# Wider first matmul in the 256-token pieces of the last layer's projections, merge and second FFN

A Trainium2 kernel in raw Bass, reviewed for correctness before it was run.

## The reference

~~~python
import math
import jax, jax.numpy as jnp
from jax import lax
import numpy as np
D_MODEL = 1024
BATCH = 1
SEQ = 256
DEPTH = 2
GRID_W = 64
CTX_LEN = 256
N_HEADS = 8
N_KV_HEADS = 2
HEAD_DIM = 64
GROUP = N_HEADS // N_KV_HEADS
ATTN_W = N_HEADS * HEAD_DIM
KV_W = N_KV_HEADS * HEAD_DIM
CONV_W = D_MODEL // 2
CONV_K = 3
WINDOW = 128
BLOCK = 128
D_FF = 2816
ROPE_THETA = 10000.0
EPS = 1e-6
N_MOD = 9
NEG_INF = -1e30
PROJ_SIZES = (ATTN_W, KV_W, KV_W, CONV_W, CONV_W, CONV_W, D_MODEL, D_MODEL)
PROJ_W = ATTN_W + 2 * KV_W + 3 * CONV_W + 2 * D_MODEL
kernel_name = 'hybrid_dit_gqa_sink_shortconv_macaron'
def _split_points(sizes):
    return [int(s) for s in np.cumsum(sizes)[:-1]]
def rmsnorm(x, w):
    xf = x.astype(jnp.float32)
    y = xf * lax.rsqrt(jnp.mean(xf * xf, axis=-1, keepdims=True) + EPS)
    return (y * w.astype(jnp.float32)).astype(x.dtype)
def modulate(h, shift, scale):
    return h * (1 + scale) + shift
def swiglu(h, wi, wo):
    a, g = jnp.split(h @ wi, 2, axis=-1)
    return (jax.nn.silu(g) * a) @ wo
def axial_rope_tables(n_rows):
    row = jnp.broadcast_to(jnp.arange(n_rows)[:, None], (n_rows, GRID_W)).reshape(-1)
    col = jnp.broadcast_to(jnp.arange(GRID_W)[None, :], (n_rows, GRID_W)).reshape(-1)
    n_freq = HEAD_DIM // 4
    inv = ROPE_THETA ** (-jnp.arange(n_freq, dtype=jnp.float32) / n_freq)
    ang_r = row.astype(jnp.float32)[:, None] * inv
    ang_c = col.astype(jnp.float32)[:, None] * inv
    return (jnp.cos(ang_r)[:, None, :], jnp.sin(ang_r)[:, None, :],
            jnp.cos(ang_c)[:, None, :], jnp.sin(ang_c)[:, None, :])
def _rot_half(y, cos, sin):
    y1, y2 = jnp.split(y, 2, axis=-1)
    return jnp.concatenate([y1 * cos - y2 * sin, y2 * cos + y1 * sin], axis=-1)
def apply_axial_rope(t, tables):
    cos_r, sin_r, cos_c, sin_c = tables
    tr, tc = jnp.split(t.astype(jnp.float32), 2, axis=-1)
    out = jnp.concatenate([_rot_half(tr, cos_r, sin_r), _rot_half(tc, cos_c, sin_c)], axis=-1)
    return out.astype(t.dtype)
def _sink_logits(sink, lead_shape, n_q):
    s = sink.astype(jnp.float32).reshape(N_KV_HEADS, GROUP)[:, :, None, None]
    return jnp.broadcast_to(s, tuple(lead_shape) + (N_KV_HEADS, GROUP, n_q, 1))
def windowed_attention_with_context(q, k, v, kc, vc, sink):
    B, S = q.shape[0], q.shape[1]
    nb = S // BLOCK
    L = kc.shape[1]
    scale = HEAD_DIM ** -0.5
    qb = q.reshape(B, nb, BLOCK, N_KV_HEADS, GROUP, HEAD_DIM)
    pad = ((0, 0), (BLOCK, BLOCK), (0, 0), (0, 0))
    kp = jnp.pad(k, pad).reshape(B, nb + 2, BLOCK, N_KV_HEADS, HEAD_DIM)
    vp = jnp.pad(v, pad).reshape(B, nb + 2, BLOCK, N_KV_HEADS, HEAD_DIM)
    kw = jnp.concatenate([kp[:, :-2], kp[:, 1:-1], kp[:, 2:]], axis=2)
    vw = jnp.concatenate([vp[:, :-2], vp[:, 1:-1], vp[:, 2:]], axis=2)
    s_loc = jnp.einsum('bnqkgd,bnjkd->bnkgqj', qb, kw, preferred_element_type=jnp.float32) * scale
    s_ctx = jnp.einsum('bnqkgd,bjkd->bnkgqj', qb, kc, preferred_element_type=jnp.float32) * scale
    blk = jnp.arange(nb)[:, None, None]
    qpos = blk * BLOCK + jnp.arange(BLOCK)[None, :, None]
    kpos = (blk - 1) * BLOCK + jnp.arange(3 * BLOCK)[None, None, :]
    valid = (jnp.abs(kpos - qpos) <= WINDOW) & (kpos >= 0) & (kpos < S)
    s_loc = jnp.where(valid[None, :, None, None], s_loc, NEG_INF)
    logits = jnp.concatenate([s_ctx, s_loc, _sink_logits(sink, (B, nb), BLOCK)], axis=-1)
    p = jax.nn.softmax(logits, axis=-1).astype(v.dtype)
    p_ctx, p_loc = p[..., :L], p[..., L:L + 3 * BLOCK]
    o = (jnp.einsum('bnkgqj,bjkd->bnqkgd', p_ctx, vc)
         + jnp.einsum('bnkgqj,bnjkd->bnqkgd', p_loc, vw))
    return o.reshape(B, S, ATTN_W)
def context_attention(qc, kc, vc, sink):
    B, L = qc.shape[0], qc.shape[1]
    qg = qc.reshape(B, L, N_KV_HEADS, GROUP, HEAD_DIM)
    s = jnp.einsum('bqkgd,bjkd->bkgqj', qg, kc, preferred_element_type=jnp.float32) * (HEAD_DIM ** -0.5)
    logits = jnp.concatenate([s, _sink_logits(sink, (B,), L)], axis=-1)
    p = jax.nn.softmax(logits, axis=-1)[..., :L].astype(vc.dtype)
    return jnp.einsum('bkgqj,bjkd->bqkgd', p, vc).reshape(B, L, ATTN_W)
def short_conv(u, w):
    up = jnp.pad(u, ((0, 0), (1, 1), (0, 0)))
    return up[:, :-2] * w[0] + up[:, 1:-1] * w[1] + up[:, 2:] * w[2]
def gated_merge(o_attn, y_conv, ga, gb, w_oa, w_ob, w_out):
    m = jax.nn.sigmoid(ga) * (o_attn @ w_oa) + jax.nn.sigmoid(gb) * (y_conv @ w_ob)
    return m @ w_out
def trunk_layer(x, xc, c_act, cc_act, tables, w_ada, b_ada, norm_w, ffn1_wi, ffn1_wo, w_in,
                conv_w, sink, w_oa, w_ob, w_out, ffn2_wi, ffn2_wo, last):
    B, S = x.shape[0], x.shape[1]
    L = xc.shape[1]
    mod = (c_act @ w_ada + b_ada).reshape(B, N_MOD, 1, D_MODEL)
    modc = (cc_act @ w_ada + b_ada).reshape(N_MOD, D_MODEL)
    x = x + 0.5 * mod[:, 2] * swiglu(modulate(rmsnorm(x, norm_w[0]), mod[:, 0], mod[:, 1]), ffn1_wi, ffn1_wo)
    xc = xc + 0.5 * modc[2] * swiglu(modulate(rmsnorm(xc, norm_w[0]), modc[0], modc[1]), ffn1_wi, ffn1_wo)
    splits = _split_points(PROJ_SIZES)
    h = modulate(rmsnorm(x, norm_w[1]), mod[:, 3], mod[:, 4])
    hc = modulate(rmsnorm(xc, norm_w[1]), modc[3], modc[4])
    zq, zk, zv, zb, zc, zu, zga, zgb = jnp.split(h @ w_in, splits, axis=-1)
    if last:
        ck, cv = jnp.split(hc @ w_in[:, ATTN_W:ATTN_W + 2 * KV_W], 2, axis=-1)
    else:
        cq, ck, cv, cb, cc, cu, cga, cgb = jnp.split(hc @ w_in, splits, axis=-1)
    kc = ck.reshape(B, L, N_KV_HEADS, HEAD_DIM)
    vc = cv.reshape(B, L, N_KV_HEADS, HEAD_DIM)
    q = apply_axial_rope(zq.reshape(B, S, N_HEADS, HEAD_DIM), tables)
    k = apply_axial_rope(zk.reshape(B, S, N_KV_HEADS, HEAD_DIM), tables)
    v = zv.reshape(B, S, N_KV_HEADS, HEAD_DIM)
    o_attn = windowed_attention_with_context(q, k, v, kc, vc, sink)
    y_conv = zb * short_conv(zc * zu, conv_w)
    x = x + mod[:, 5] * gated_merge(o_attn, y_conv, zga, zgb, w_oa, w_ob, w_out)
    x = x + 0.5 * mod[:, 8] * swiglu(modulate(rmsnorm(x, norm_w[2]), mod[:, 6], mod[:, 7]), ffn2_wi, ffn2_wo)
    if not last:
        oc_attn = context_attention(cq.reshape(B, L, N_HEADS, HEAD_DIM), kc, vc, sink)
        yc_conv = cb * short_conv(cc * cu, conv_w)
        xc = xc + modc[5] * gated_merge(oc_attn, yc_conv, cga, cgb, w_oa, w_ob, w_out)
        xc = xc + 0.5 * modc[8] * swiglu(modulate(rmsnorm(xc, norm_w[2]), modc[6], modc[7]), ffn2_wi, ffn2_wo)
    return x, xc
def setup_inputs(seed: int = 0) -> dict:
    key = jax.random.key(seed)
    ks = jax.random.split(key, 20)
    def nrm(k, shape, scale):
        return jax.random.normal(k, shape, jnp.float32) * scale
    return {
        'x': nrm(ks[0], (BATCH, SEQ, D_MODEL), 1.0),
        'c': nrm(ks[1], (BATCH, D_MODEL), 1.0),
        'ctx': nrm(ks[2], (BATCH, CTX_LEN, D_MODEL), 1.0),
        'c_ctx': nrm(ks[3], (D_MODEL,), 1.0),
        'w_ada': nrm(ks[4], (DEPTH, D_MODEL, N_MOD * D_MODEL), 0.5 * D_MODEL ** -0.5),
        'b_ada': nrm(ks[5], (DEPTH, N_MOD * D_MODEL), 0.02),
        'norm_w': 1.0 + nrm(ks[6], (DEPTH, 3, D_MODEL), 0.02),
        'ffn1_wi': nrm(ks[7], (DEPTH, D_MODEL, 2 * D_FF), D_MODEL ** -0.5),
        'ffn1_wo': nrm(ks[8], (DEPTH, D_FF, D_MODEL), D_FF ** -0.5),
        'w_in': nrm(ks[9], (DEPTH, D_MODEL, PROJ_W), D_MODEL ** -0.5),
        'conv_w': nrm(ks[10], (DEPTH, CONV_K, CONV_W), CONV_K ** -0.5),
        'sink': nrm(ks[11], (DEPTH, N_HEADS), 0.5),
        'w_oa': nrm(ks[12], (DEPTH, ATTN_W, D_MODEL), ATTN_W ** -0.5),
        'w_ob': nrm(ks[13], (DEPTH, CONV_W, D_MODEL), CONV_W ** -0.5),
        'w_out': nrm(ks[14], (DEPTH, D_MODEL, D_MODEL), D_MODEL ** -0.5),
        'ffn2_wi': nrm(ks[15], (DEPTH, D_MODEL, 2 * D_FF), D_MODEL ** -0.5),
        'ffn2_wo': nrm(ks[16], (DEPTH, D_FF, D_MODEL), D_FF ** -0.5),
        'final_norm_w': 1.0 + nrm(ks[17], (D_MODEL,), 0.02),
    }
def reference(x, c, ctx, c_ctx, w_ada, b_ada, norm_w, ffn1_wi, ffn1_wo, w_in, conv_w, sink,
              w_oa, w_ob, w_out, ffn2_wi, ffn2_wo, final_norm_w):
    ROWS = x.shape[1] // GRID_W
    tables = axial_rope_tables(ROWS)
    c_act = jax.nn.silu(c)
    cc_act = jax.nn.silu(c_ctx)
    xc = ctx
    for i in range(DEPTH):
        x, xc = trunk_layer(x, xc, c_act, cc_act, tables, w_ada[i], b_ada[i], norm_w[i],
                            ffn1_wi[i], ffn1_wo[i], w_in[i], conv_w[i], sink[i],
                            w_oa[i], w_ob[i], w_out[i], ffn2_wi[i], ffn2_wo[i],
                            i == DEPTH - 1)
    return rmsnorm(x, final_norm_w)
_drawn_inputs = setup_inputs
def setup_inputs(seed=0):
    import zlib
    import numpy as np
    out = dict(_drawn_inputs(seed))
    spreads = {}
    factors = {'ctx': 3.357, 'norm_w': 4.582, 'sink': 8.0, 'final_norm_w': 2.88}
    for name, (base, spread) in spreads.items():
        noise = np.random.default_rng([zlib.crc32(name.encode()), seed]).standard_normal(out[name].shape)
        drawn = base * np.exp(spread * noise) if base else spread * noise
        out[name] = __import__('jax').numpy.asarray(drawn.astype(out[name].dtype))
    for name, factor in factors.items():
        out[name] = (out[name] * factor).astype(out[name].dtype)
    return out
~~~

## The kernel before

This version passed the check below.

Parts that the change does not touch are left out, as marked.

~~~python
from contextlib import ExitStack
import numpy as np
import concourse.bass as bass
from concourse import mybir
P = 128
F32 = mybir.dt.float32
F32R = mybir.dt.float32r
ALU = mybir.AluOpType
ACT = mybir.ActivationFunctionType
AX_X = mybir.AxisListType.X
D = 1024
DC = D // P
SEQ = 256
CTX = 256
TOK = SEQ + CTX
DEPTH = 2
NMOD = 9
HEADS, KV_HEADS, HD = 8, 2, 64
ATTN_W, KV_W, CONV_W = HEADS * HD, KV_HEADS * HD, D // 2
CC = CONV_W // P
CONV_K = 3
WINDOW = 128
GRID_W = 64
DFF = 2816
FC = DFF // P
GROUPS = FC // 2
EPS = 1e-6
SCALE = HD ** -0.5
NEG = -1e30
# ... lines 30 to 36 left out
RING = 4
PIECE = 8 * P
V_NORM, V_CONV, V_FIN, V_C = 0, 48, 72, 80
V_BADA = 96
NVEC = V_BADA + DEPTH * NMOD * DC
def shape_constants():
    d = np.arange(P) % HD
    t = np.arange(SEQ)
    pos = np.where((d < HD // 2)[:, None], (t // GRID_W)[None, :], (t % GRID_W)[None, :]).astype(np.float32)
    inv = (np.float32(10000.0) ** (-(d % (HD // 4)).astype(np.float32) / np.float32(HD // 4))).astype(np.float32)
    ang = (pos * inv[:, None]).astype(np.float32)
    rot = np.zeros((P, P))
    for i in range(P):
        if i % (HD // 2) < HD // 4:
            rot[i + HD // 4, i] = -1.0
        else:
            rot[i - HD // 4, i] = 1.0
    q, k = np.arange(P)[:, None], np.arange(P)[None, :]
    return np.concatenate([np.cos(ang), np.sin(ang), rot, np.eye(P), np.full((P, P), 1.0 / D),
                           np.where(k <= q, 0.0, NEG), np.where(k >= q, 0.0, NEG)], axis=1).astype(np.float32)
N_CONST = 2 * SEQ + 5 * P
N_SOON = 2 * SEQ + P
SHORT_AT = 112
LEAD = 16
def span(t):
    at = SHORT_AT if t == SEQ else 0
    return slice(at, at + t)
WI_P, WO_P, OA_P, OB_P, OUT_P = 4 * GROUPS, FC, CC, CC, DC
UNITS = ["kv", "q0", "q1", "c0", "u0", "b0", "c1", "u1", "b1"] + [f"g{i}" for i in range(8)]
PROJ_P = 2 * len(UNITS)
ACT_UNITS = [u for u, k in enumerate(UNITS) if k[0] in "qkcg"]
DVE_UNITS = [u for u, k in enumerate(UNITS) if k[0] in "ub"]
def piece_plan():
    first, n, ways = {}, 0, []
    for l in range(DEPTH):
        for name, count in (("wi1", WI_P), ("wo1", WO_P), ("proj", PROJ_P), ("oa", OA_P), ("ob", OB_P),
                            ("out", OUT_P), ("wi2", WI_P), ("wo2", WO_P)):
            first[name, l] = n
            ways += [4 if name == "proj" and j in (1, 3, 4, 5) else 2 if name == "oa" else 1 for j in range(count)]
            n += count
    at, loaded = [0] * RING, []
    for j, w in enumerate(ways):
        at[j % RING] += 16 * w
        loaded.append(at[j % RING])
    return first, loaded, n
FIRST, LOADED, PIECES = piece_plan()
ADA_BATCHES = ((0, "wi", 2, 4), (0, "wo", 6, 2), (1, "wi", 8, 4), (1, "wo", 12, 2), (2, "wi", 14, 4))
def ada_batch(f, which):
    return next((b for b, (g, w, _, _) in enumerate(ADA_BATCHES) if (g, w) == (f, which)), None)
QUARTERS = 4
# ... lines 87 to 93 left out
PAIRS = 4
def bank_of(m):
    return (m + 4) % 8
def build(nc, x, c, ctx, c_ctx, w_ada, b_ada, norm_w, ffn1_wi, ffn1_wo, w_in, conv_w, sink, w_oa, w_ob, w_out,
          ffn2_wi, ffn2_wo, final_norm_w, consts, out):
    stack = ExitStack()
    with stack:
        def sb(name, shape, dt=F32):
            return stack.enter_context(nc.sbuf_tensor(name, shape, dt))
        def sem(name):
            return stack.enter_context(nc.semaphore(name))
        X = sb("X", [P, DC, TOK])
        with ExitStack() as r:
            r.enter_context(nc.sbuf_tensor("h_lead", [P, LEAD], F32))
            hH = r.enter_context(nc.sbuf_tensor("hH", [P, DC, TOK], F32R))
            hL = r.enter_context(nc.sbuf_tensor("hL", [P, DC, TOK], F32R))
        with ExitStack() as r:
            nearH = r.enter_context(nc.sbuf_tensor("nearH", [P, DC, TOK], F32R))
            nearL = r.enter_context(nc.sbuf_tensor("nearL", [P, DC, TOK], F32R))
# ... lines 113 to 118 left out
        T = sb("T", [P, 4, TOK])
        cst = sb("cst", [P, N_CONST])
        VT = sb("VT", [P, NVEC])
# ... lines 122 to 132 left out
        with ExitStack() as r:
            KD = r.enter_context(nc.sbuf_tensor("KD", [P, 2, 2, TOK], F32R))
        with ExitStack() as r:
            acc = r.enter_context(nc.sbuf_tensor("acc", [P, 2, D], F32))
            with ExitStack() as s:
                GH = s.enter_context(nc.sbuf_tensor("GH", [P, FC, TOK], F32R))
                GL = s.enter_context(nc.sbuf_tensor("GL", [P, FC, TOK], F32R))
            with ExitStack() as s:
                acc2 = s.enter_context(nc.sbuf_tensor("acc2", [P, 2, D], F32))
                late_sums = s.enter_context(nc.sbuf_tensor("late_sums", [P, 2, 2, D // 32], F32))
            with ExitStack() as s:
                s.enter_context(nc.sbuf_tensor("products_front", [P, FC - 6, TOK], F32))
                adaA = s.enter_context(nc.sbuf_tensor("adaA", [P, D], F32))
                rowS = s.enter_context(nc.sbuf_tensor("rowS", [P, TOK], F32))
                adaB = s.enter_context(nc.sbuf_tensor("adaB", [P, D], F32))
                s.enter_context(nc.sbuf_tensor("products_mid", [P, 1 + FC - 4, TOK], F32))
                adaC = s.enter_context(nc.sbuf_tensor("adaC", [P, 2, D], F32))
            with ExitStack() as s:
                s.enter_context(nc.sbuf_tensor("before_squares", [P, 36, TOK], F32))
                sqT = s.enter_context(nc.sbuf_tensor("sqT", [P, 4, TOK], F32))
            with ExitStack() as s:
                def mb(name, shape, dt=F32):
                    return s.enter_context(nc.sbuf_tensor(name, shape, dt))
                QS = mb("QS", [P, HEADS, TOK], F32R)
                V32 = mb("V32", [P, TOK])
                VT32 = mb("VT32", [P, 4, P])
                YH = mb("YH", [P, CC, TOK], F32R)
                YL = mb("YL", [P, CC, TOK], F32R)
                GA = mb("GA", [P, DC, TOK])
                PT = mb("PT", [P, 4, TOK])
                with ExitStack() as s2:
                    GB = s2.enter_context(nc.sbuf_tensor("GB", [P, DC, TOK], F32))
# ... lines 165 to 168 left out
            with ExitStack() as s:
                xin = s.enter_context(nc.sbuf_tensor("xin", [P, 4, D], F32))
                vin = s.enter_context(nc.sbuf_tensor("vin", [P, 3, P], F32))
                ada0a = s.enter_context(nc.sbuf_tensor("ada0a", [P, 4, D], F32))
                s.enter_context(nc.sbuf_tensor("around_rows", [P, 9, P], F32))
                ada0b = s.enter_context(nc.sbuf_tensor("ada0b", [P, 8, D], F32))
            with ExitStack() as s:
                yout = s.enter_context(nc.sbuf_tensor("yout", [P, 2, D], F32))
                weighed = s.enter_context(nc.sbuf_tensor("weighed", [P, DC, SEQ], F32))
        by_pair = QS[:].rearrange("p (b r) t -> p b r t", r=2)
        OH, OL = by_pair[:, :, 0], by_pair[:, :, 1]
        ps = [stack.enter_context(nc.psum_tensor(f"ps{i}", [P, TOK], F32)) for i in range(4)]
        scored = stack.enter_context(nc.psum_tensor("scored", [P, 2, TOK], F32))
        turned = stack.enter_context(nc.psum_tensor("turned", [P, 2, TOK], F32))
# ... lines 183 to 239 left out
        T_AFTER = [TOK, TOK, TOK, TOK, TOK, SEQ, SEQ]
        T_NORM = [TOK, TOK, TOK, TOK, TOK, SEQ, SEQ]
# ... lines 242 to 253 left out
        def h_count(v, m, hf=None):
            hf = halves(T_NORM[v]) - 1 if hf is None else hf
            return DC * norm_half(v, 0) + h_order(v).index((m, hf)) + 1
        def h_of(v):
            return (nearH, nearL) if v == 4 else (hH, hL)
        def own(r):
# ... lines 260 to 303 left out
        BUSY = (1, 4, 6)
        FIN_DVE, FIN_ACT = (0, 1, 2, 3, 5, 6, 7), (4,)
        TURN = (0, 4, 5, 6, 7, 1, 2, 3)
# ... lines 307 to 311 left out
        def _(sp):
# ... lines 313 to 315 left out
            def first_ada(q):
                for kk, dst in enumerate((ada0a[:], ada0b[:, 0:4]) if q < 2 else (ada0b[:, 4:8], xin[:])):
                    for j in range(2):
                        at, col = j * TOK + q % 2 * SEQ, j * D + q * SEQ
                        sp.dma_start(dst[:, :, at:at + SEQ],
                                     w_ada[0].rearrange("(k p) n -> p k n", p=P)[:, 4 * kk:4 * kk + 4, col:col + SEQ]
                                     ).then_inc(ada0_loaded[2 * q + kk], 16)
            first_ada(0)
            def slot_free(n0, j, i=0):
                if isinstance(i, int):
                    wait(sp, lo_done, n0 + j + 4 * i - RING + 1)
                else:
                    sp.wait_ge(lo_done, i * 4 + (n0 + j - RING + 1))
            def load_columns(n0, j, src, kh, col, i=0):
                slot_free(n0, j, i)
                s = (n0 + j) % RING
# ... lines 332 to 363 left out
            for l in range(DEPTH):
# ... lines 365 to 367 left out
                for j in range(18):
                    u, kh = (j % 2, j // 2) if j < 4 else divmod(j, 2)
                    kind = UNITS[u]
                    i = int(kind[1]) if kind != "kv" else 0
                    if kind[0] == "q":
                        n = n0 + j
                        slot_free(n, 0)
                        dst = raw[:, n % RING, :].rearrange("p (k b r d) -> p k b r d", k=4, b=2, r=2)
                        for b in range(2):
                            for r in range(2):
                                col = Q0 + (2 * i + b + 4 * r) * HD
                                sp.dma_start(dst[:, :, b, r, :], wv[:, 4 * kh:4 * kh + 4, col:col + HD]
                                             ).then_inc(loaded[n % RING], 16)
                    else:
                        col = {"k": K0, "b": B0, "c": C0, "u": U0}[kind[0]] + 2 * P * i
                        load_columns(n0 + j, 0, w_in[l], kh, col)
                with sp.Fori(0, 4) as i:
                    for j in range(4):
# ... lines 386 to 434 left out
                        nc.gpsimd.tensor_tensor(squares[m][:, side(hf)], squares[m][:, side(hf)],
                                                squares[k][:, side(hf)], ALU.add).then_inc(sq_four, 1)
            for b in range(4):
                pool.wait_ge(sq_done, 2 * b + 2)
                nc.gpsimd.tensor_tensor(T[:, b, 0:SEQ], T[:, b, 0:SEQ], T[:, b, SEQ:TOK], ALU.add).then_inc(sq_four, 1)
            load_ada(0)
            load_ada(1)
            add_squares(1)
            add_squares(2)
            load_ada(2)
            load_ada(3)
            add_squares(3)
            load_ada(4)
            for v in range(4, 7):
                add_squares(v)
        @block.tensor
        def _(pe):
            mm = nc.tensor.matmul
            def triple(dst, wa, wb, ra, rb, start, stop, group_check=True):
                kw = {} if group_check else {"skip_group_check": True}
                mm(dst, wa, ra, start=start, stop=False, **kw)
                mm(dst, wa, rb, start=False, stop=False, **kw)
                return mm(dst, wb, ra, start=False, stop=stop, **kw)
            def ada_sums(q):
                wait(pe, row_out, q)
                for k in range(DC):
                    if k % 4 == 0:
                        pe.wait_ge(ada0_loaded[2 * q + k // 4], 32)
                    for h in range(2):
                        g = 2 * (k % 2) + h
                        at = h * TOK + q % 2 * SEQ
                        last = mm(ps[5][32 * g:32 * g + 2, 0:SEQ], cact[:, :, k], ada0[8 * (q // 2) + k][:, at:at + SEQ],
                                  start=(k < 2), stop=(k >= DC - 2), skip_group_check=True)
                last.then_inc(ada_used, 1)
            def ada_turn(n):
                pe.wait_ge(row_out, n + 1)
                wait(pe, ada_out, n)
                for q in range(2):
                    last = nc.tensor.transpose(ps[6][:, q * P:(q + 1) * P], rowS[:, q * P:(q + 1) * P], ident)
                last.then_inc(ada_T, 1)
            def ada_spread_out(b):
# ... lines 476 to 481 left out
                for r in range(4):
                    last = mm(ps[6][32 * r:32 * r + 32, 0:2 * DC * count], sel[:],
                              sums.rearrange("p (n r) -> p n r", r=4)[:, :, r], start=True, stop=True, skip_group_check=True)
                last.then_inc(ada_spread, 1)
            def ada_late(b):
                pe.wait_ge(x_ready, x_count(b, DC - 1, 1))
                ada_spread_out(b)
            def opening(n0, v, ts, mids={}, between=None, ahead={}):
                nh = halves(T_NORM[v])
                banks = lambda j: 2 * (j % 2)
                def weights(j, k, b):
                    return slice(k * 2 * P + b * P, k * 2 * P + (b + 1) * P)
                def chunk(js, kk, cols, rows, mid=None, first=None):
                    for j in js:
                        s = (n0 + j) % RING
                        if v == 0 and kk == 0:
                            pe.wait_ge(half_lo, j + 1)
                        if v == 0 and kk in (2, 4):
                            pe.wait_ge(lo_done, j + 1)
                        for b in range(2):
                            w = weights(j, kk % 4, b)
                            mm(ps[banks(j) + b][:, cols], wH[:, s, w], h_of(v)[0][:, kk, rows], start=(kk == 0 and cols.start == 0), stop=False,
                               skip_group_check=True)
                            if v == 0 and b == 1 and j == js[0] and first is not None:
                                first()
                            mm(ps[banks(j) + b][:, cols], wL[:, s, w], h_of(v)[0][:, kk, rows], start=False, stop=False,
                               skip_group_check=True)
                        if v > 0 and j == js[0] and first is not None:
                            first()
                    if mid is not None:
                        mid()
                    pe.wait_ge(h_lo, h_count(v, kk) if cols.stop - cols.start == TOK or kk >= 4 else h_count(v, kk, cols.start // SEQ))
                    for j in js:
                        s = (n0 + j) % RING
                        for b in range(2):
                            last = mm(ps[banks(j) + b][:, cols], wH[:, s, weights(j, kk % 4, b)], h_of(v)[1][:, kk, rows],
                                      start=False, stop=(kk == DC - 1), skip_group_check=True)
                    return last
                if v == 0:
                    for js, kks in (([0, 1], range(4)), ([2, 3], (4, 5)), ([2], (6, 7)), ([3], (6, 7))):
                        for kk in kks:
                            if kk in ahead:
                                ahead[kk]()
                            pe.wait_ge(h_hi, h_count(v, kk))
                            last = chunk(js, kk, slice(0, TOK), slice(0, TOK), first=mids.get(kk))
                        if kks[-1] in (3, 7):
                            last.then_inc(w_used, len(js))
                    return
                for hf in range(nh):
                    pe.wait_ge(x_ready, x_count(v, 4, nh - 1))
                    both = [j for j in (0, 1) if hf < halves(ts[j])]
                    pe.wait_ge(lo_done, n0 + both[-1] + 1)
                    for kk in range(4):
                        pe.wait_ge(h_hi, h_count(v, kk, hf))
                        last = chunk(both, kk, side(hf), h_span(v, hf), mids.get((hf, kk, "within")))
                    if hf == 0 and between is not None:
                        between()
                last.then_inc(w_used, 2)
                for kk in (4, 6):
                    for j in (2, 3):
                        t = ts[j - 2]
                        pe.wait_ge(lo_done, n0 + j + 1)
                        for k in (kk, kk + 1):
                            pe.wait_ge(h_hi, h_count(v, k))
                            last = chunk([j], k, slice(0, t), span(t) if nh == 1 else slice(0, t))
                        if kk == 6:
                            last.then_inc(w_used, 1)
            def columns_piece(n0, j, banks, kh, t, i=0, cs=None, rows=(hH, hL)):
                cs = slice(0, t) if cs is None else cs
                s = (n0 + j) % RING
                pe.wait_ge(lo_done, i * 4 + (n0 + j + 1))
                for k in range(4):
                    kk = 4 * kh + k
                    ws = [slice(k * 2 * P + b * P, k * 2 * P + (b + 1) * P) for b in range(2)]
                    for b, w in enumerate(ws):
                        last = triple(ps[banks + b][:, 0:t], wH[:, s, w], wL[:, s, w], rows[0][:, kk, cs], rows[1][:, kk, cs],
                                      kk == 0, kk == DC - 1, False)
                last.then_inc(w_used, 1)
            def rows_piece(n0, j, k, ra, rb, t, start, stop, i=0, bank_wait=None):
                s = (n0 + j) % RING
                pe.wait_ge(lo_done, i * 4 + (n0 + j + 1))
                for m in range(DC):
                    if bank_wait is not None:
                        bank_wait(m)
                    last = triple(ps[bank_of(m)][:, 0:t], wH[:, s, m * P:(m + 1) * P], wL[:, s, m * P:(m + 1) * P],
                                  ra[:, bass.ds(k, 1), span(t)].rearrange("p a t -> p (a t)") if not isinstance(k, int) else ra[:, k, span(t)],
                                  rb[:, bass.ds(k, 1), span(t)].rearrange("p a t -> p (a t)") if not isinstance(k, int) else rb[:, k, span(t)],
                                  start, stop, False)
                    if stop and m < DC - 1:
                        last.then_inc(acc_mm, 1)
                last.then_inc(w_used, 1)
            def last_rows(n0, k, ra, rb, t, v):
                pe.wait_ge(lo_done, n0 + k + 2)
                nh = halves(t)
                for hf in range(nh):
                    rows = span(t) if nh == 1 else side(hf)
                    for at, m in enumerate(TURN):
                        if hf == 1:
                            pe.wait_ge(x_ready, x_count(v, at, 0))
                        for kk in (k, k + 1):
                            s = (n0 + kk) % RING
                            ws = slice(m * P, (m + 1) * P)
                            last = triple(ps[bank_of(m)][:, side(hf)], wH[:, s, ws], wL[:, s, ws], ra[:, kk, rows],
                                          rb[:, kk, rows], False, kk == k + 1, False)
                        if at < DC - 1 or hf < nh - 1:
                            last.then_inc(acc_mm, 1)
# ... lines 588 to 608 left out
            def single_sum(v, m):
# ... lines 610 to 617 left out
                for tb in range(2):
                    last = mm(ps[4][:, tb * P:(tb + 1) * P], squares[m][:, tb * P:(tb + 1) * P], meanM,
                              start=(m == 0 and tb == 0), stop=(m == 7), skip_group_check=True)
                if m == 7:
                    last.then_inc(mean_mm, 1)
# ... lines 623 to 633 left out
            def keep_busy(n):
                for _ in range(n):
                    mm(ps[0][:, 0:P], ident, cst[:, 0:P], start=True, stop=True, skip_group_check=True)
            def mean_squares(v, hf):
                q = norm_half(v, hf)
                wait(pe, x_ready, x_count(v, DC - 1 if hf else 0, halves(T_NORM[v]) - 1))
                for m in sum_tiles(v):
# ... lines 641 to 644 left out
                    for tb in range(2):
                        cs = slice(hf * SEQ + tb * P, hf * SEQ + (tb + 1) * P)
                        last = mm(ps[norm_bank(hf)][:, 2 * tb:2 * tb + 2], squares[m][:, cs], meanM[:, 0:2],
                                  start=(m == 0 and tb == 0), stop=(m == 6), skip_group_check=True)
                last.then_inc(mean_mm, 1)
            def mean_first(hf, b):
# ... lines 651 to 654 left out
                for tb in range(2):
                    at = hf * SEQ + tb * P
                    last = mm(ps[4][:, at:at + P], first_squares[hf][:, b, tb * P:(tb + 1) * P], meanM,
                              start=(hf == 0 and b == 0 and tb == 0), stop=(b == 3), skip_group_check=True)
                if (hf, b) == (1, 3):
                    last.then_inc(mean_mm, 2)
            def stir(n, bank=7):
                for _ in range(n):
                    mm(ps[bank][:, 0:P], blank, blank, start=True, stop=True, skip_group_check=True)
            def spread_roots(v, hf):
                pe.wait_ge(rms_inv, norm_half(v, hf) + 1 if v > 0 else 2)
# ... lines 666 to 669 left out
            def second_norm(v):
                return {(0, 1, "within"): lambda: mean_squares(v, 1), (0, 2, "within"): lambda: spread_roots(v, 1)}
            def ffn(f, v):
                l, name = f // 2, "12"[f % 2]
                t = T_NORM[v]
                n0 = FIRST["wi" + name, l]
                def first_group():
                    if n0 > 0:
                        opening(n0, v, (t, t), second_norm(v) if halves(t) == 2 else {},
                                (lambda: ada_late(v)) if v == 3 else None)
                        return
                    opening(n0, v, (t, t), {1: lambda: ada_turn(1), 3: lambda: ada_turn(2), 5: lambda: ada_turn(3)},
                            None, {1: lambda: ada_sums(1), 3: lambda: ada_sums(2), 5: lambda: ada_sums(3)})
                def group(i, batch=None):
                    pe.wait_ge(a_out, i * 2 + 2 * GROUPS * f)
                    for j in range(4):
                        if j == 1:
                            pe.wait_ge(g_silu, i * 2 + 2 * GROUPS * f)
                        columns_piece(n0, j, 2 * (j % 2), j // 2, t, i, span(t))
                        if batch is not None and j == 1:
                            ada_spread_out(batch)
                b = ada_batch(f, "wi")
                first_group()
                if b is None:
                    with pe.Fori(1, GROUPS) as i:
                        group(i)
                else:
                    for i in range(1, GROUPS - 2):
                        group(i)
                    group(GROUPS - 2, b)
                    group(GROUPS - 1)
                n0 = FIRST["wo" + name, l]
                if b is not None:
                    pe.wait_ge(ada_out, QUARTERS + 2 * (b + 1))
                def bank_wait(m):
                    if m == 4:
                        pe.wait_ge(a_out, 2 * GROUPS * (f + 1))
# ... lines 707 to 709 left out
                for j in range(RING):
                    rows_piece(n0, j, j, GH, GL, t, j == 0, False, bank_wait=bank_wait if j == 0 else None)
                with pe.Fori(1, FC // RING) as i:
                    for j in range(RING):
                        rows_piece(n0, j, i * RING + j, GH, GL, t, False, False, i)
                pe.wait_ge(g_lo, 2 * GROUPS * (f + 1))
                last_rows(n0, FC - 2, GH, GL, t, v + 1)
            def rope(l, bi):
# ... lines 718 to 720 left out
                if o >= 2:
                    pe.wait_ge(rope_done, 5 * l + o - 1)
                mm(ps[4 + o % 2][:, 0:SEQ], rotM, T[:, min(bi, 3), 0:SEQ], start=True, stop=True).then_inc(rope_mm, 1)
            def unit_banks_free(l, u):
                if u >= 2:
# ... lines 726 to 730 left out
            def scores(l, i):
# ... lines 732 to 739 left out
                for q in range(2 if j == 2 else 1):
                    qs = slice((j + q) * P, (j + q + 1) * P)
                    dst = slice(0, TOK) if j < 2 else slice(q * CTX, (q + 1) * CTX)
                    for n in range(2):
                        for r in range(2):
                            last = mm(scored[:, r, dst], QS[:, 2 * b + r, qs], KD[:, r, n, keys],
                                      start=(n == 0 and q == 0), stop=(n == 1), skip_group_check=True)
                last.then_inc(s_mm, 1)
            def transpose_probs(l, i):
# ... lines 749 to 760 left out
            def weigh_values(l, i):
# ... lines 762 to 765 left out
                for kb in range(nk):
                    for r in range(2):
                        rows = slice(r * HD, (r + 1) * HD)
                        if j == 2:
                            src, dst = PT[:, 2 * r, kb * CTX:(kb + 1) * CTX], turned[rows, 0, 0:SEQ]
                        else:
                            src = PT[:, 2 * r:2 * r + 2, kb * P:(kb + 1) * P]
                            dst = turned[rows, 0, 0:SEQ].rearrange("p (t q) -> p t q", t=2)
                        last = mm(dst, VT32[:, (2 if j == 2 else 0) + kb, rows], src, start=(kb == 0),
                                  stop=(kb == nk - 1), skip_group_check=True)
                last.then_inc(pv_mm, 1)
            def mixers(l):
# ... lines 778 to 782 left out
                for h in range(4, PROJ_P):
                    u, kh = h // 2, h % 2
                    if h == 4:
                        if l == 0:
# ... lines 787 to 789 left out
                        rope(l, h - 5)
                        rope(l, h - 4)
                    if h == 5:
                        for tb in range(4):
                            last = nc.tensor.transpose(ps[6][:, tb * P:(tb + 1) * P], V32[:, tb * P:(tb + 1) * P],
                                                       ident)
                        last.then_inc(v_T, 1)
                    i = due(l, h, 3)
                    if i is not None and i % tiles(l) > 0:
                        weigh_values(l, i)
                    i = due(l, h, 2)
                    if i is not None:
                        transpose_probs(l, i)
                    i = due(l, h, 0)
                    if i is not None:
                        scores(l, i)
                    if kh == 0:
                        unit_banks_free(l, u)
                    columns_piece(n0 + h, 0, 2 * (u % 2), kh, t, rows=h_of(3 * l + 1))
                def oa_bank(m):
                    if m == 0:
                        pe.wait_ge(o_lo, 8 if l == 0 else 12)
                    if m == 4:
                        pe.wait_ge(proj_act, 26 * (l + 1))
                for k in range(4):
                    rows_piece(FIRST["oa", l] + k, 0, k, OH, OL, t, k == 0, k == 3, bank_wait=oa_bank if k == 0 else None)
                def ob_bank(m):
                    pe.wait_ge(oa_out, 8 * l + m + 1)
                pe.wait_ge(y_lo, 4 * (l + 1))
                for k in range(4):
                    rows_piece(FIRST["ob", l] + k, 0, k, YH, YL, t, k == 0, k == 3, bank_wait=ob_bank if k == 0 else None)
                def out_bank(m):
                    pe.wait_ge(ob_out, 8 * l + m + 1)
                for k in range(DC - 2):
                    pe.wait_ge(m_lo, 8 * l + k + 1)
                    rows_piece(FIRST["out", l] + k, 0, k, hH, hL, t, k == 0, False,
                               bank_wait=out_bank if k == 0 else None)
                pe.wait_ge(m_lo, 8 * (l + 1))
                last_rows(FIRST["out", l], DC - 2, hH, hL, t, v + 1)
            pe.wait_ge(blank_set, 1)
            stir(12)
# ... lines 831 to 867 left out
        def _(act):
# ... lines 869 to 963 left out
            def silu_evac(f, t, i):
# ... lines 965 to 969 left out
                for b in range(2):
# ... lines 971 to 973 left out
                    else:
                        dst = GH[:, bass.ds(i * 2 + b, 1), span(t)].rearrange("p a t -> p (a t)")
                    av(dst, T[:, 2 + b, 0:t], ACT.Copy).then_inc(g_hi, 1)
            def ffn_act(f, v):
                l, name = f // 2, "12"[f % 2]
# ... lines 979 to 1014 left out
            def mixers_act(l):
# ... lines 1016 to 1040 left out
                def unit_evac(u):
# ... lines 1042 to 1044 left out
                    if kind == "kv":
                        av(T[:, 3, :], banks[0][:], ACT.Copy).then_inc(proj_act, 1)
                        av(V32[:], banks[1][:], ACT.Copy).then_inc(proj_act, 1)
                    elif kind[0] == "q":
                        for b in range(2):
                            bi = 2 * int(kind[1]) + b
                            if bi == 3:
                                act.wait_ge(q_lo, 5 * l + 1)
                            av(T[:, bi, 0:t], banks[b][:, 0:t], ACT.Copy).then_inc(proj_act, 1)
                    elif kind[0] == "c":
                        if kind == "c1":
                            act.wait_ge(y_lo, 4 * l + 2)
                        for b in range(2):
                            av(cC[:, b, 0:t], banks[b][:, 0:t], ACT.Copy).then_inc(proj_act, 1)
                    else:
                        i = int(kind[1])
                        if i == 4:
                            act.wait_ge(y_lo, 4 * l + 4)
                        G = GA if i < 4 else GB
# ... lines 1064 to 1066 left out
                def conv_high(pair):
                    for b in range(2):
                        act.wait_ge(proj_dve, 8 * l + 2 * DVE_UNITS.index(5 + 3 * pair) + b + 1)
                        av(YH[:, 2 * pair + b, span(t)], cY[:, b, 0:t], ACT.Copy).then_inc(y_hi, 1)
                hi(n0 + 4)
                hi(n0 + 5)
# ... lines 1073 to 1112 left out
                for m in range(DC):
                    act.wait_ge(ob_sum, 8 * l + m + 1)
                    av(hH[:, m, span(t)], GB[:, m, 0:t], ACT.Copy).then_inc(m_hi, 1)
                    if m in (0, 3):
                        hi(FIRST["out", l] + 2 + m // 3)
# ... lines 1118 to 1138 left out
        def _(dve):
# ... lines 1140 to 1163 left out
            def ada_evac(q):
# ... lines 1165 to 1168 left out
                bias = bias.unsqueeze(3).broadcast_to([P, 2, 2, 2])
                tt(dst, part[:, :, :, 0, 0:2], bias, ALU.add).then_inc(ada_part, 1)
                dve.wait_ge(ada_part, q + 1)
                tt(dst, part[:, :, :, 1, 0:2], dst, ALU.add).then_inc(ada_out, 1)
            def batch_evac(b):
                _, _, first, count = ADA_BATCHES[b]
# ... lines 1175 to 1178 left out
                for v in range(2):
                    tt(mod[:, first:first + count, :, v], part[:, v], bias, ALU.add).then_inc(ada_out, 1)
            def ada_tile(dst, src, n, folded):
                k = n % DC
                dve.wait_ge(ada_loaded[k % 4], 16 * (n // 4 + 1))
                if k == 0:
                    wait(dve, ada_folded, folded)
                for v in range(2):
                    if k == 0:
                        ts(dst[:, v, :], src, cact[:, v, k:k + 1], None, ALU.mult).then_inc(acc_step, 1)
                    else:
                        dve.wait_ge(acc_step, 2 * n - 1 + v)
                        stt(dst[:, v, :], src, cact[:, v, k:k + 1], dst[:, v, :], ALU.mult, ALU.add).then_inc(acc_step, 1)
            def fold(src, dst, n):
                dve.wait_ge(acc_step, 2 * DC * (n + 1))
                nc.vector.tensor_reduce(dst, src[:].rearrange("p v (c i) -> p (v c) i", i=32), AX_X, ALU.add,
                                        apply_transpose=True).then_inc(ada_folded, 1)
            def inverse_root(v, hf):
                dve.wait_ge(rms, norm_half(v, hf) + 1)
# ... lines 1198 to 1210 left out
            def low(v, m, hf):
                dve.wait_ge(h_hi, h_count(v, m, hf))
                stt(h_of(v)[1][:, m, h_span(v, hf)], T[:, m % 2, side(hf)], mod[:, 9 * (v // 3) + 3 * (v % 3), m, hf:hf + 1],
                    h_of(v)[0][:, m, h_span(v, hf)].bitcast(F32), ALU.add, ALU.subtract).then_inc(h_lo, 1)
            def gate(r, i, hf):
                l, q = (r - 1) // 3, (r - 1) % 3
# ... lines 1217 to 1324 left out
            def scale_vector(v, need=None, ks=slice(0, DC)):
                mi = 9 * (v // 3) + 3 * (v % 3)
                dve.wait_ge(ada_out, ada_ready(mi + 1) if need is None else need)
                nk = ks.stop - ks.start
                mark(stt(normA[:, ks], mod[:, mi + 1, ks], 1.0,
# ... lines 1330 to 1443 left out
            def mixers_dve(l):
# ... lines 1445 to 1453 left out
                def unit_evac(u):
# ... lines 1455 to 1462 left out
                    else:
                        for b in range(2):
                            w = cY[:, b, 0:t]
                            tt(w, banks[b][:, 0:t], w, ALU.mult).then_inc(proj_dve, 1)
                def per_head(columns, b):
                    return columns[:].rearrange("p (l r b) -> p l b r", l=DEPTH, r=2)[:, l, b]
# ... lines 1469 to 1593 left out
_INS = ["x", "c", "ctx", "c_ctx", "w_ada", "b_ada", "norm_w", "ffn1_wi", "ffn1_wo", "w_in", "conv_w", "sink", "w_oa",
        "w_ob", "w_out", "ffn2_wi", "ffn2_wo", "final_norm_w"]
def kernel(**inputs):
# ... lines 1597 to 1600 left out
    for name in _INS + ["shape_consts"]:
        a = shape_constants() if name == "shape_consts" else np.ascontiguousarray(inputs[name])
        arrays[f"in_{name}"] = a
        args.append(nc.dram_tensor(f"in_{name}", a.shape, mybir.dt.from_np(a.dtype), kind="ExternalInput").ap())
    args.append(nc.dram_tensor("out", (1, SEQ, D), F32, kind="ExternalOutput").ap())
# ... lines 1606 to 1609 left out
~~~

## The change

In the last layer most pieces stream only the 256 image tokens. The change lets the first matmul of some such pieces stream `MORE = 16` further columns, so the tensor engine has a slightly longer first stream at the start of those pieces. The extra columns go to PSUM columns 256 to 271 of the same bank, which the short evacuations do not read, so results stay the same. `triple` takes an optional `longer` pair of destination and moving operand. `columns_piece` and `rows_piece` build that pair only for the short spans.

~~~diff
--- before.py
+++ after.py
@@ -57,8 +57,9 @@
 N_CONST = 2 * SEQ + 5 * P
 N_SOON = 2 * SEQ + P
 SHORT_AT = 112
 LEAD = 16
+MORE = 16
 def span(t):
     at = SHORT_AT if t == SEQ else 0
     return slice(at, at + t)
 WI_P, WO_P, OA_P, OB_P, OUT_P = 4 * GROUPS, FC, CC, CC, DC
@@ -449,11 +450,14 @@
                 add_squares(v)
         @block.tensor
         def _(pe):
             mm = nc.tensor.matmul
-            def triple(dst, wa, wb, ra, rb, start, stop, group_check=True):
+            def triple(dst, wa, wb, ra, rb, start, stop, group_check=True, longer=None):
                 kw = {} if group_check else {"skip_group_check": True}
-                mm(dst, wa, ra, start=start, stop=False, **kw)
+                if longer is None:
+                    mm(dst, wa, ra, start=start, stop=False, **kw)
+                else:
+                    mm(longer[0], wa, longer[1], start=start, stop=False, **kw)
                 mm(dst, wa, rb, start=False, stop=False, **kw)
                 return mm(dst, wb, ra, start=False, stop=stop, **kw)
             def ada_sums(q):
                 wait(pe, row_out, q)
@@ -545,29 +549,35 @@
                             pe.wait_ge(h_hi, h_count(v, k))
                             last = chunk([j], k, slice(0, t), span(t) if nh == 1 else slice(0, t))
                         if kk == 6:
                             last.then_inc(w_used, 1)
-            def columns_piece(n0, j, banks, kh, t, i=0, cs=None, rows=(hH, hL)):
+            def columns_piece(n0, j, banks, kh, t, i=0, cs=None, rows=(hH, hL), long_first=False):
                 cs = slice(0, t) if cs is None else cs
                 s = (n0 + j) % RING
                 pe.wait_ge(lo_done, i * 4 + (n0 + j + 1))
                 for k in range(4):
                     kk = 4 * kh + k
                     ws = [slice(k * 2 * P + b * P, k * 2 * P + (b + 1) * P) for b in range(2)]
                     for b, w in enumerate(ws):
+                        longer = None
+                        if long_first and (k, b) == (0, 0):
+                            longer = (ps[banks][:, 0:t + MORE], rows[0][:, kk, cs.start:cs.stop + MORE])
                         last = triple(ps[banks + b][:, 0:t], wH[:, s, w], wL[:, s, w], rows[0][:, kk, cs], rows[1][:, kk, cs],
-                                      kk == 0, kk == DC - 1, False)
+                                      kk == 0, kk == DC - 1, False, longer)
                 last.then_inc(w_used, 1)
             def rows_piece(n0, j, k, ra, rb, t, start, stop, i=0, bank_wait=None):
                 s = (n0 + j) % RING
                 pe.wait_ge(lo_done, i * 4 + (n0 + j + 1))
                 for m in range(DC):
                     if bank_wait is not None:
                         bank_wait(m)
+                    longer = None
+                    if t == SEQ and start and m == 0:
+                        longer = (ps[bank_of(m)][:, 0:t + MORE], ra[:, k, SHORT_AT:SHORT_AT + t + MORE])
                     last = triple(ps[bank_of(m)][:, 0:t], wH[:, s, m * P:(m + 1) * P], wL[:, s, m * P:(m + 1) * P],
                                   ra[:, bass.ds(k, 1), span(t)].rearrange("p a t -> p (a t)") if not isinstance(k, int) else ra[:, k, span(t)],
                                   rb[:, bass.ds(k, 1), span(t)].rearrange("p a t -> p (a t)") if not isinstance(k, int) else rb[:, k, span(t)],
-                                  start, stop, False)
+                                  start, stop, False, longer)
                     if stop and m < DC - 1:
                         last.then_inc(acc_mm, 1)
                 last.then_inc(w_used, 1)
             def last_rows(n0, k, ra, rb, t, v):
@@ -684,9 +694,9 @@
                     pe.wait_ge(a_out, i * 2 + 2 * GROUPS * f)
                     for j in range(4):
                         if j == 1:
                             pe.wait_ge(g_silu, i * 2 + 2 * GROUPS * f)
-                        columns_piece(n0, j, 2 * (j % 2), j // 2, t, i, span(t))
+                        columns_piece(n0, j, 2 * (j % 2), j // 2, t, i, span(t), long_first=(t == SEQ and j == 0))
                         if batch is not None and j == 1:
                             ada_spread_out(batch)
                 b = ada_batch(f, "wi")
                 first_group()
@@ -804,9 +814,9 @@
                     if i is not None:
                         scores(l, i)
                     if kh == 0:
                         unit_banks_free(l, u)
-                    columns_piece(n0 + h, 0, 2 * (u % 2), kh, t, rows=h_of(3 * l + 1))
+                    columns_piece(n0 + h, 0, 2 * (u % 2), kh, t, rows=h_of(3 * l + 1), long_first=(t == SEQ))
                 def oa_bank(m):
                     if m == 0:
                         pe.wait_ge(o_lo, 8 if l == 0 else 12)
                     if m == 4:
~~~

## The check

The check is the build for the chip, then a run in the instruction-level simulator with its race detector on. The run must end, and the outputs must be finite and agree with the reference within bounds. The ways it can end:

A. it passes
B. a data race: two accesses to the same memory (SBUF, PSUM or DRAM) that nothing orders, a PSUM bank conflict among them
C. a semaphore race: a wait that different increments can meet, or an increment or clear that is not ordered with a wait and can change what the wait sees
D. deadlock or hang: instructions wait on each other for ever, whether the build finds the cycle, the simulator stops, or the run times out
E. NaN or inf turns up in an output or on the way
F. wrong values: finite, but they differ from the reference by more than the check allows
G. a read of memory that was never written or still holds another tile's data, or an access out of bounds
H. the build refuses the kernel: no space, an operand or instruction that the hardware rules do not allow, or a check of the builder such as low-precision accumulation
I. the chip stops the program with an error

## The review, before the run

The change adds no semaphore and moves no wait. What is new is 16 more moving columns read from SBUF and 16 more PSUM columns written. Each needs an owner, an order and finite contents.

**PSUM extent and flags.** `ps[banks][:, 0:t + MORE]` is 272 fp32 columns of a 512-column bank, so one bank still holds the output. The Trainium skill's PSUM page says a start matmul clears the written-bits of the whole bank in the quadrants it touches. The wider start therefore clears nothing more than before, and it sets bits on 0:272.
- The next matmuls of the group write 0:256 with `start=False` and accumulate as before.
- In the projections `long_first=(t == SEQ)` also holds for `kh == 1`. There kk is 4 and start is False, so columns 256:272 add onto what the `kh == 0` piece left in the same bank. They are never read.
- In the FFN only j == 0 is long, so kh is 0 and start is True.
- `rows_piece` requires `start and m == 0`, which is bank 4 only.

**PSUM order.** The short evacuations read `0:t`. The full-width kv reads (`banks[0][:]`) come before q1 reuses bank 0, behind `unit_banks_free`. Bank 4 is guarded by `oa_bank`, `ob_bank` and `out_bank`. In the FFN, `pe.wait_ge(a_out, ...)` comes before j == 0. Each wait already had to cover the bank for columns 0:256. Later users of these banks begin with a start matmul, as `single_sum` does.

**Projection reads, layer 1.** `cs` is 0:256, so the long read is `nearH[:, 0 or 4, 0:272]`. `T_NORM[4]` is TOK, so the context half is written. `opening` waits on `h_hi` for both halves before h = 4. The next writer of these bytes is the merge's `hH[:, m, span(t)]`, gated by `ob_sum`, which follows all projection matmuls in PE order.

**FFN 2 and `out` reads.** `hH[:, 0, 112:384]` takes in columns 368:384. `h_lead` shifts hH by 16, so these bytes are `nearH[:, 0, 384:400]`: normalised context tokens, finite and written as F32R. Later hH writes in this layer cover only 112:368, so nothing overwrites them during the reads.

**`wo` and `oa` reads.** Columns 368:384 of `GH[:, 0]` and `OH[:, 0]` are the same bytes, because QS starts where GH starts. FFN f = 2 ran with t = TOK and wrote all of GH row 0. Layer 1 writes queries in 0:256 and O in 112:368, so the leftovers are finite and F32R. `yout` reuses row 0 only after the final sums.

**`ob` read.** Before YH lie QS (8 rows), V32 (1) and VT32 (1), so YH row 0 is GH row 10, which f = 2 also filled. `adaA` begins at row 16 and does not touch it. The conv scratch appears to share GB's space, from row 30.

**Build.** `longer` uses Python integers only. Inside `pe.Fori` for `wo`, start is False, so the register-valued k never reaches the new slice. In the `wi` loop, k and b are Python values. 272 moving columns is under 512, and `skip_group_check` is still passed. Only the high part is lengthened, at most to column 384 of 512.

**Numerics.** Columns 0:256 get the same products in the same order.

**Counts.** `w_used`, `acc_mm` and the other increments stay on the same last instructions.

The place that deserves least trust is the stale strip 368:384 of hH, GH, OH and YH. Its safety rests on earlier full-width phases and on address aliasing, and part of the allocation (lines 113 to 118, 122 to 132 and 165 to 168) is not shown. A hidden scratch buffer there, or in near columns 256:272, would give a race or an unwritten read. The visible offsets show none.

Chances: A 0.88, B 0.04, C 0.005, D 0.005, E 0.02, F 0.015, G 0.02, H 0.01, I 0.005.

Forecast: A

## The result

The version read memory that it had not written, or went out of bounds.

~~~text
RuntimeError: Attempt to read data for sbuf tensor QS (id: 46) accessed memory that's potentially conflicting with
  - GH (line 139, 
~~~

## The repair

A later version passed the same check. Against the failing version:

~~~diff
--- before.py
+++ after.py
@@ -564,25 +564,22 @@
                         last = triple(ps[banks + b][:, 0:t], wH[:, s, w], wL[:, s, w], rows[0][:, kk, cs], rows[1][:, kk, cs],
                                       kk == 0, kk == DC - 1, False, longer)
                 last.then_inc(w_used, 1)
             def rows_piece(n0, j, k, ra, rb, t, start, stop, i=0, bank_wait=None):
                 s = (n0 + j) % RING
                 pe.wait_ge(lo_done, i * 4 + (n0 + j + 1))
                 for m in range(DC):
                     if bank_wait is not None:
                         bank_wait(m)
-                    longer = None
-                    if t == SEQ and start and m == 0:
-                        longer = (ps[bank_of(m)][:, 0:t + MORE], ra[:, k, SHORT_AT:SHORT_AT + t + MORE])
                     last = triple(ps[bank_of(m)][:, 0:t], wH[:, s, m * P:(m + 1) * P], wL[:, s, m * P:(m + 1) * P],
                                   ra[:, bass.ds(k, 1), span(t)].rearrange("p a t -> p (a t)") if not isinstance(k, int) else ra[:, k, span(t)],
                                   rb[:, bass.ds(k, 1), span(t)].rearrange("p a t -> p (a t)") if not isinstance(k, int) else rb[:, k, span(t)],
-                                  start, stop, False, longer)
+                                  start, stop, False)
                     if stop and m < DC - 1:
                         last.then_inc(acc_mm, 1)
                 last.then_inc(w_used, 1)
             def last_rows(n0, k, ra, rb, t, v):
                 pe.wait_ge(lo_done, n0 + k + 2)
                 nh = halves(t)
                 for hf in range(nh):
                     rows = span(t) if nh == 1 else side(hf)
                     for at, m in enumerate(TURN):
@@ -689,19 +686,19 @@
                                 (lambda: ada_late(v)) if v == 3 else None)
                         return
                     opening(n0, v, (t, t), {1: lambda: ada_turn(1), 3: lambda: ada_turn(2), 5: lambda: ada_turn(3)},
                             None, {1: lambda: ada_sums(1), 3: lambda: ada_sums(2), 5: lambda: ada_sums(3)})
                 def group(i, batch=None):
                     pe.wait_ge(a_out, i * 2 + 2 * GROUPS * f)
                     for j in range(4):
                         if j == 1:
                             pe.wait_ge(g_silu, i * 2 + 2 * GROUPS * f)
-                        columns_piece(n0, j, 2 * (j % 2), j // 2, t, i, span(t), long_first=(t == SEQ and j == 0))
+                        columns_piece(n0, j, 2 * (j % 2), j // 2, t, i, span(t))
                         if batch is not None and j == 1:
                             ada_spread_out(batch)
                 b = ada_batch(f, "wi")
                 first_group()
                 if b is None:
                     with pe.Fori(1, GROUPS) as i:
                         group(i)
                 else:
                     for i in range(1, GROUPS - 2):
~~~

## Which parts matter

Each of these was run through the same check:

- only the part of the repair at lines 579 to 579 (from `start, stop, False, longer)`) of the failing version: read memory that it had not written, or went out of bounds ("RuntimeError: Attempt to read data for sbuf tensor hH (id: 8) accessed memory that's potentially conflicting with /   - nearH (line 112, ")
- only the part of the repair at lines 698 to 698 (from `columns_piece(n0, j, 2 * (j % 2), j // 2, t, i, span(t), long_first=(t`) of the failing version: read memory that it had not written, or went out of bounds, as before
- the repair without its part at lines 573 to 575 (from `longer = None`) of the failing version: passed the check
- the repair without its part at lines 698 to 698 (from `columns_piece(n0, j, 2 * (j % 2), j // 2, t, i, span(t), long_first=(t`) of the failing version: read memory that it had not written, or went out of bounds ("RuntimeError: Attempt to read data for sbuf tensor hH (id: 8) accessed memory that's potentially conflicting with /   - nearH (line 112, ")

## Why

The fault is the moving operand of the lengthened first matmul wherever its 16 extra columns were last written through another tensor. The simulator refuses a matmul whose moving operand reads through one tensor bytes that still belong to another. Finite contents do not matter.

**The first message, QS against GH.** `OH` is a view of `QS`: `by_pair = QS[:].rearrange(...)`, `OH, OL = by_pair[:, :, 0], by_pair[:, :, 1]`. `GH` and `QS` are each the first tensor in their own `ExitStack`, opened at the same place behind `acc`, so row 0 of both is the same memory.
- FFN f = 2 runs with t = TOK, and `silu_evac` writes `GH[:, ..., span(t)]`, which is columns 0:512. Row 0 then belongs to GH.
- In layer 1 `scores` reads QS in 0:256 if `j` stays below 2 there, which lines left out decide, and the unlengthened `rows_piece` read is `ra[:, k, span(t)]`, which is 112:368. The writers themselves are among the lines left out.
- The merge starts with the `oa` pieces. At k = 0, m = 0 the new condition `t == SEQ and start and m == 0` holds. The operand is `ra[:, k, SHORT_AT:SHORT_AT + t + MORE]`, columns 112:384 of QS row 0.
- Columns 368:384 were last written as GH. The read is refused. Of the QS reads on the tensor engine, this is the only one that the change lengthened.

**The second message, hH against nearH.** It appears once the `rows_piece` reads no longer use `longer`. In FFN f = 3, t is `T_NORM[5]`, which is SEQ, so `group` passes `long_first=(t == SEQ and j == 0)`. The long read is `rows[0][:, kk, cs.start:cs.stop + MORE]`, that is `hH[:, 0, 112:384]`. `h_lead` puts hH 16 elements behind nearH, so hH columns 368:384 are nearH columns 384:400. They hold context values of norm 4, written as nearH. The layer's later hH writes shown, such as `hH[:, m, span(t)]`, end at column 368.

**What cures it.** Two edits are both needed.
- Dropping `longer` from the `triple` call in `rows_piece` (line 579) removes the QS read. Alone it fails with the hH message.
- Dropping `long_first` in `group` (line 698) removes the hH read. Alone it fails as before.

Deleting lines 573 to 575 is not needed: the repair without that part passed, because `longer` was then computed and never used. The two edits are a cure, since the foreign bytes are no longer read. The price is that the longer stream is given up at those places.

The `long_first=(t == SEQ)` in the projections stays and passes. There the strip is nearH columns 256:272, read through nearH itself, and norm 4 wrote them with `T_NORM[4]` = TOK.

**Not settled.** The `ob` read (YH row 0, by the printed sizes the bytes of GH row 10) and the `out` read (hH row 0) should be refused for the same reason. The `wo` read goes through GH itself and might be allowed. None of these was run alone. The first message is cut off after GH and may name further tensors.

## On a chip

Probably no harm: by the code shown the extra bytes are leftovers of earlier full-width phases, and their products go to PSUM columns 256 to 271, which the short evacuations do not read. This rests on the printed code, with some writers and evacuations left out, and no run on a chip is shown. The refusal comes from the simulator's record of which tensor owns the bytes.

## The review in hindsight

The review found the shared bytes and their last writers and drew the wrong conclusion. The step that went wrong is to treat this as enough: "Layer 1 writes queries in 0:256 and O in 112:368, so the leftovers are finite and F32R." The two sentences before it say that columns 368:384 of `OH[:, 0]` are the bytes of `GH[:, 0]` and that FFN f = 2 wrote them. Together they say that a read through QS touches bytes last written through GH, which the simulator refuses whatever they contain. The review took finite and ordered to be enough and did not ask whether bytes last written under one name may be read under another.

The `hH` paragraph repeats the slip: "these bytes are `nearH[:, 0, 384:400]`: normalised context tokens, finite and written as F32R."

The closing paragraph rightly trusted this strip least. It then looked for "A hidden scratch buffer there" and said "The visible offsets show none", although the visible pairs QS over GH and hH over nearH were the conflict. G got 0.02. The printed `ExitStack` blocks, together with `SHORT_AT + t + MORE` = 384 against the end of `span(SEQ)` at 368, point to it before any run.

The judgement of the projection read was right: that part stayed in the repaired version, which passed.

## What to carry to other kernels

When a change widens a read, ask for each added column which tensor name last wrote those bytes, not only whether they hold finite numbers. Where tensors share memory through nested allocation scopes, a strip that the current phase does not write may still belong to the earlier tensor, and then the simulator refuses a matmul whose moving operand reads it through the new name. Ask this at every call site: here the widening by 16 columns passed through nearH, which had been the last to write them, and failed through QS and hH, which had not.
